# A change to a kernel

A Trainium2 kernel in raw Bass. Each change is traced through the code before it is run; then its result is given, and at the end why.

## The inputs

From the reference program:

~~~python
D_MODEL = 1024
BATCH = 1
SEQ = 512
DEPTH = 2
GRID_W = 64
CTX_LEN = 256
N_MIXERS = 2
N_HEADS = 16
HEAD_DIM = D_MODEL // N_HEADS
NA_KH = 8
NA_KW = 16
SWA_KV_HEADS = 4
SWA_GROUP = N_HEADS // SWA_KV_HEADS
SWA_WINDOW = 128
SWA_BLOCK = 128
D_FF = 4 * D_MODEL
ROPE_BASE = 10000.0
NORM_EPS = 1e-6
NEG_INF = -1e30
N_NA_LAYERS = (DEPTH + 1) // 2
N_SWA_LAYERS = DEPTH // 2
EPS = 1e-6
DA_HEADS = 8
DA_QK_DIM = 64
DA_V_DIM = 2 * DA_QK_DIM
DA_WIDTH = DA_HEADS * DA_V_DIM
Q_BLOCK = 128
ML_HEADS = 4
ML_QK_DIM = 128
ML_V_DIM = 256
ML_WIDTH = ML_HEADS * ML_V_DIM
ML_CHUNK = 128
CONV_WIDTH = 4
SG_GROUPS = 8
SG_CHUNK = 128
SG_WIDTH = 2 * D_MODEL
SG_GROUP_DIM = SG_WIDTH // SG_GROUPS
EVEN_SIZES = (
    DA_HEADS * 2 * DA_QK_DIM,
    DA_HEADS * 2 * DA_QK_DIM,
    DA_WIDTH,
    DA_WIDTH,
    2 * ML_HEADS * ML_QK_DIM,
    ML_WIDTH,
    ML_HEADS,
    ML_HEADS,
    ML_WIDTH,
    ML_WIDTH,
)
EVEN_IN = sum(EVEN_SIZES)
ODD_SIZES = (SG_WIDTH, SG_WIDTH, SG_WIDTH)
def setup_inputs(seed=0):
    out = dict(first_inputs(seed))
    for name, value in second_inputs(seed + 1).items():
        if name != "x":
            out[name + "_2"] = value
    return out
def setup_inputs(seed=0):
    import zlib
    import numpy as np
    out = dict(_drawn_inputs(seed))
    spreads = {}
    factors = {'g_mix': 8.0,
     'g_mlp': 2.837,
     'na_q_gain': 8.0,
     'na_k_gain': 8.0,
     'na_rpb': 8.0,
     'swa_q_gain': 8.0,
     'swa_k_gain': 8.0,
     'swa_sink': 8.0,
     'l0_b_igate_2': 64.0,
     'l0_conv_b_2': 28.59,
     'l0_lambda_q1_2': 18.622,
     'l0_lambda_k1_2': 3.608,
     'l0_lambda_q2_2': 3.496,
     'l0_lambda_k2_2': 200.0,
     'l1_sg_norm_g_2': 29.44,
     'l0_pre_g_2': 3.869,
     'l0_b_fgate_2': 3.567,
     'l0_da_head_g_2': 8.0,
     'l0_ml_head_g_2': 8.0,
     'l0_post_g_2': 6.79,
     'l1_pre_g_2': 4.105,
     'l1_b_spatial_2': 7.535,
     'l1_post_g_2': 7.058}
    for name, (base, spread) in spreads.items():
        noise = np.random.default_rng([zlib.crc32(name.encode()), seed]).standard_normal(out[name].shape)
        drawn = base * np.exp(spread * noise) if base else spread * noise
        out[name] = __import__('jax').numpy.asarray(drawn.astype(out[name].dtype))
    for name, factor in factors.items():
        out[name] = (out[name] * factor).astype(out[name].dtype)
    return out
~~~

## The kernel

This version passes the check below. Parts that the changes do not touch are left out, as marked.

~~~python
from contextlib import ExitStack
import numpy as np
import concourse.bass as bass
from concourse import mybir
ALU = mybir.AluOpType
ACT = mybir.ActivationFunctionType
F32 = mybir.dt.float32
F32R = mybir.dt.float32r
AX_X = mybir.AxisListType.X
P = 128
DM = 1024
KT = DM // P
LAT = 512
CTX = 256
TOK = LAT + CTX
HEADS = 16
DH = 64
PAIRS = HEADS // 2
# ... lines 19 to 23 left out
GRID_H, LOC = 8, 256
# ... lines 25 to 43 left out
CONST_COLS = [("ident", P), ("ones", P), ("halves", P), ("swap", P), ("cos", LAT), ("sin", LAT),
# ... lines 45 to 53 left out
        self.sem, self.base = sem, CREDIT
    def plan(self, before=(), body=(), rounds=0, after=()):
# ... lines 56 to 60 left out
    def at(self, name, i=None, back=0):
        before, body, after = self.parts
        if name in before:
            return self.base + before.index(name) + 1
        if name in after:
            return self.base + len(before) + len(body) * self.rounds + after.index(name) + 1
        const = self.base + len(before) + body.index(name) + 1 - back * len(body)
        return i * len(body) + const
    def so_far(self, i=None):
        before, body, _ = self.parts
# ... lines 71 to 83 left out
        before, body, _ = self.parts
# ... lines 85 to 110 left out
def allocate(nc, ctx):
# ... lines 112 to 116 left out
    m.sem = sem
# ... lines 118 to 125 left out
    m.cst = sb("cst_sb", [P, CST["swap"][1]])
# ... lines 127 to 130 left out
    m.bank = ctx.enter_context(nc.psum_tensor("bank", [P, 8, 512], F32))
# ... lines 132 to 135 left out
    m.A, m.D, m.G, m.E = (Steps(sem(x)) for x in
                          ("scalar_steps", "vector_steps", "gpsimd_steps", "tensor_steps"))
# ... lines 138 to 147 left out
    def spent(name, n):
        m.counted[name][1] += n
    m.shared, m.spent = shared, spent
# ... lines 151 to 156 left out
def cst(m, name):
    a, b = CST[name]
    return m.cst[:, a:b]
# ... lines 160 to 184 left out
        ins = eng.tensor_tensor(m.wl[:, s, w], m.raw[:, s, w], m.wh[:, s, w].bitcast(F32), ALU.subtract)
# ... lines 186 to 211 left out
def keep_busy(pe, m, out, n):
    for _ in range(n):
        pe.matmul(out, cst(m, "ones"), m.cst[:, 0:LAT], start=True, stop=True)
# ... lines 215 to 242 left out
class Stats:
# ... lines 244 to 262 left out
    def sum(self, pe, outs):
        pe.wait_ge(*self.added(5))
        for x, part in enumerate((self.acc, self.sq[0], self.sq[1])):
            if x:
                pe.wait_ge(*self.squared(5 + x))
            for out, cut in outs:
                ins = pe.matmul(out, cst(self.m, "ones"), cut(part), start=(x == 0), stop=(x == 2))
# ... lines 270 to 281 left out
class Norm:
# ... lines 283 to 299 left out
    def pe(self, pe):
        m, D = self.m, self.m.D
        pe.wait_ge(D.sem, D.at(f"n_add{KT - 1}"))
        for a, b, _ in spans(self.tok):
            ins = pe.matmul(m.lin[0][:, a:b], cst(m, "ones"), self.acc[:, a:b], start=True, stop=True)
# ... lines 305 to 312 left out
class Ahead:
    def __init__(self, m, first, second, slots):
# ... lines 315 to 317 left out
        for s in range(2):
            m.spent(f"ahead_in{s}", 16 * len(self.loads[s]))
        m.spent("ahead_hi", slots)
        m.spent("ahead_lo", slots)
# ... lines 322 to 342 left out
        ins = eng.tensor_tensor(m.wl[:, s, w], m.raw[:, s, w], m.wh[:, s, w].bitcast(F32), ALU.subtract)
# ... lines 344 to 353 left out
class Apply:
    def __init__(self, m, rstd, tok, gain, shift, tmp, by_columns=False):
# ... lines 356 to 359 left out
        for x in ("scaled", "high", "low"):
            m.spent("norm_" + x, len(self.items))
# ... lines 362 to 366 left out
    def act(self, act, first=0, last=None):
        m = self.m
        for n, (k, a, b, w) in list(enumerate(self.items))[first:last]:
# ... lines 370 to 426 left out
def prologue(nc, m):
    A, D, E = m.A, m.D, m.E
    FIRST = 8
    with ExitStack() as ctx:
# ... lines 431 to 445 left out
        with nc.Block() as block:
            @block.sync
            def _(sp):
                sp.dma_start(m.vec[:, :], m.in_vec).then_inc(vec_in, 16)
                sp.dma_start(m.cst[:, :], m.in_cst[:, 0:CST["swap"][1]]).then_inc(m.small_in, 16)
# ... lines 451 to 472 left out
            def _(pe):
# ... lines 474 to 486 left out
                pe.matmul(m.bank[:, 5, 0:2], cst(m, "ones"), m.misc[:, 2:4], start=True,
# ... lines 488 to 494 left out
            def _(dve):
# ... lines 496 to 508 left out
                dve.tensor_reduce(m.sel[:, :], cst(m, "ident").rearrange("p (g c) -> p c g", g=4)[:, 0:2, :], AX_X,
# ... lines 510 to 516 left out
                for n, (name, f) in enumerate((("q_na", DH ** -0.5), ("q_swa", DH ** -0.5),
# ... lines 518 to 544 left out
class Modulation:
# ... lines 546 to 553 left out
    def half(i, j):
        return (4 + 6 * i + j), 26 + 3 * i + (0, 0, 1, 2, 2, 1)[j], (0, 1, 0, 0, 1, 1)[j]
# ... lines 556 to 563 left out
        m, at = self.m, self.step
# ... lines 565 to 578 left out
    def turn(self, pe, out, place):
        for t in range(2):
            for x in range(2):
                q = (2 * t + x) * P
                ins = pe.transpose(out[:, q:q + P], self.acc[:, place, x, t * P:t * P + P], cst(self.m, "ident"))
# ... lines 584 to 592 left out
    def columns(self, pe, out, place):
        for t in range(2):
            for x in range(2):
                ins = pe.matmul(out[:, 2 * t + x:2 * t + x + 1], self.acc[:, place, x, t * P:t * P + P],
                                cst(self.m, "ones")[:, 0:1], start=True, stop=True)
        return ins
def mlp_stage(nc, m, layer, tok, rstd, first, second):
# ... lines 600 to 602 left out
    with ExitStack() as ctx:
# ... lines 604 to 642 left out
        with nc.Block() as block:
            @block.sync
            def _(sp):
                if ada:
# ... lines 647 to 650 left out
                    def modulation(i, j):
                        h, chunk, part = ada.half(i, j)
# ... lines 653 to 811 left out
            def _(dve):
# ... lines 813 to 840 left out
                def modulation(i, j):
                    h, chunk, part = ada.half(i, j)
# ... lines 843 to 847 left out
                def added(name, i, out, chunks):
                    dve.wait_ge(E.sem, E.at(name, i))
                    for x, c in enumerate(chunks):
# ... lines 851 to 908 left out
class Attention:
    def __init__(self, sb, m, units, s_sb, sink=None, kn="kn", v_step="e_v"):
        self.m, self.units, self.s_sb, self.sink, self.kn, self.v_step = m, units, s_sb, sink, kn, v_step
        n = len(units)
        self.n = n
        self.per = n // len({u["head"] for u in units})
# ... lines 915 to 919 left out
        for u in range(n):
# ... lines 921 to 927 left out
            e += [f"pt{u}"]
            self.order.append((f"pt{u}", (u + 1) % 2, "A"))
# ... lines 930 to 936 left out
    def near(self, u):
        return self.units[u]["near"]
# ... lines 939 to 949 left out
    def soft(self, act, i, u):
        m, A, st = self.m, self.m.A, self.stat[:, u, :]
        act.wait_ge(m.D.sem, m.D.at(("mn" if self.sink is not None else "m") + str(u), i))
        act.wait_ge(*self.two_back(m.E, "pt", u, i))
# ... lines 954 to 962 left out
    def act(self, act, i, banks, pt_copies, y_rows, yh, y_tok, between):
        m, A = self.m, self.m.A
        self.soft(act, i, 0)
        for u in range(self.n):
            if u + 1 < self.n:
                self.soft(act, i, u + 1)
            act.wait_ge(m.E.sem, m.E.at(f"pt{u}", i))
            own(act, A, i)
            for dst, src in pt_copies(u, m.lin[banks.buffer(f"pt{u}")]):
# ... lines 972 to 984 left out
        bank, st = m.lin[2 + u % 2], self.stat[:, u, :]
# ... lines 986 to 1045 left out
        bank, near = m.lin[2 + u % 2], self.near(u)
# ... lines 1047 to 1051 left out
    def pe(self, pe, i, banks, query, keys, weigh):
# ... lines 1053 to 1055 left out
        for u in range(self.n):
# ... lines 1057 to 1059 left out
            freed = banks.freed(f"pt{u}", i)
# ... lines 1061 to 1064 left out
            out = m.lin[banks.buffer(f"pt{u}")]
            for n, c in enumerate(cols):
                ins = pe.transpose(out[:, n * P:n * P + P], self.e[:, u % 2, c:c + P], cst(m, "ident"))
            ins.then_inc(*m.E.mark(f"pt{u}"))
# ... lines 1069 to 1076 left out
        ins = dve.scalar_tensor_tensor(out=m.h[:, n, a:b], in0=m.lin[buffer][:, a:b],
                                       scalar=m.mod[:, layer, gate, n, w:w + 1], in1=m.h[:, n, a:b],
                                       op0=ALU.mult, op1=ALU.add)
    ins.then_inc(*m.D.mark(f"e_{name}"))
PER_UNIT = ("scored", "turned", "weighed", "maxed", "exped", "copied", "inverted", "normed")
class Count:
    def __init__(self, sem, base=0):
        self.sem, self.base = sem, base
    def at(self, n):
        return self.sem, self.base + n
# ... lines 1087 to 1098 left out
def na_stage(nc, m):
    A, D, E = m.A, m.D, m.E
    QK, NEAR = 3, 4
    with ExitStack() as ctx:
# ... lines 1103 to 1109 left out
        e = sb("e", [P, 2, LOC + CTX])
        pt = sb("pt", [P, 2, LOC + CTX])
        stat = sb("stat", [P, 2, 16])
        norm = Apply(m, m.rstd, TOK, lambda k, w: m.gsc[:, 0, 0, k, w:w + 1],
                     lambda k, w: m.mod[:, 0, 0, k, w:w + 1],
                     [pt[:, 0, :], pt[:, 1, :], s_sb[:, :, :].rearrange("p h n -> p (h n)")], by_columns=True)
        after = Stats(m, (qkn[:, 0, 0, :], qkn[:, 0, 1, :]), qkn[:, 1, 0, :], m.rstd[:, :])
# ... lines 1117 to 1123 left out
        scored, turned, weighed, maxed, exped, copied, inverted, normed = (m.shared(n) for n in PER_UNIT)
# ... lines 1125 to 1137 left out
        fill = {f: n for n, f in enumerate(fills)}
        projected, summed_sq = (0, 1, 3), (2, 4, 5)
        chunk_at, c = {}, 8
        for n, at in ((3, (1, 3)), (4, (7,)), (5, (9,)), (6, (12,)), (7, (14,)), (8, (17,)), (9, (19,)), (10, (22,)),
                      (11, (24,)), (12, (27,)), (13, (29,)), (14, (32, 33)), (15, (34, 36))):
# ... lines 1143 to 1162 left out
        use = {x: n for n, x in enumerate(order)}
# ... lines 1164 to 1172 left out
        def half(hd):
            return slice(DH * hd, DH * hd + DH)
        WHOLE, UPPER, LOWER = slice(0, P), slice(0, DH), slice(DH, P)
# ... lines 1176 to 1186 left out
        with nc.Block() as block:
# ... lines 1188 to 1258 left out
            def _(act):
# ... lines 1260 to 1273 left out
                def rstd(i, p):
                    n = use["qk", i, summed_sq[p]]
                    act.wait_ge(*lin.ready(n))
                    act.activation(sq[:, p, :], lin.out(n), ACT.Ln, bias=m.misc[:, 0:1],
                                   scale=1.0 / DH).then_inc(lin.free[n % 2].sem)
# ... lines 1279 to 1295 left out
                def exps(G):
# ... lines 1297 to 1299 left out
                    if G:
                        act.wait_ge(*turned.at(G))
                    if t < NEAR:
# ... lines 1303 to 1305 left out
                        for hd in range(2):
                            ins = act.activation(e[:, hd, LOC:LOC + CTX], s[:, hd, LOC:LOC + CTX], ACT.Exp,
                                                 bias=st[:, 4 + hd:5 + hd], accum_out=st[:, 10 + hd:11 + hd])
                    else:
                        for hd in range(2):
                            for c in range(2):
                                q = 2 * hd + c
                                ins = act.activation(e[:, hd, c * CTX:c * CTX + CTX],
                                                     s[:, hd, c * CTX:c * CTX + CTX], ACT.Exp,
                                                     bias=st[:, 4 + q:5 + q], accum_out=st[:, 8 + q:9 + q])
                    ins.then_inc(exped.sem)
                def copy(G):
                    i, t = groups[G]
                    act.wait_ge(*turned.at(G + 1))
                    if G:
                        act.wait_ge(*weighed.at(G))
                    act.activation(pt[:, :, :], banks(G), ACT.Copy).then_inc(copied.sem)
                def high_y(G):
# ... lines 1324 to 1328 left out
                    else:
                        ins = act.activation(yh[:, i % 4, LAT:TOK], banks(G)[:, 0, 0:CTX], ACT.Copy)
# ... lines 1331 to 1345 left out
                for G, (i, t) in enumerate(groups):
# ... lines 1347 to 1377 left out
            def _(dve):
                def normalise_qk(i, p):
# ... lines 1380 to 1384 left out
                    else:
                        for x in range(2):
                            y, c = qk_part(i, p)[:, x, :], slice(x * CTX, x * CTX + CTX)
# ... lines 1388 to 1390 left out
                def maximum(G):
# ... lines 1392 to 1404 left out
                    dve.tensor_reduce(st[:, 2:4], s[:, :, LOC:LOC + CTX], AX_X, ALU.max, negate=True)
# ... lines 1406 to 1413 left out
                def normalise(G):
# ... lines 1415 to 1417 left out
                    if t < NEAR:
# ... lines 1419 to 1422 left out
                        for hd in range(2):
                            x = e[:, hd, local(t).start:LOC + CTX]
                            ins = dve.tensor_scalar(x, x, st[:, 12 + hd:13 + hd], None, ALU.mult)
                    else:
                        dve.reciprocal(st[:, 12:16], st[:, 8:12]).then_inc(inverted.sem)
                        dve.wait_ge(*inverted.at(G + 1))
                        for q in range(4):
                            x = e[:, q // 2, q % 2 * CTX:q % 2 * CTX + CTX]
                            ins = dve.tensor_scalar(x, x, st[:, 12 + q:13 + q], None, ALU.mult)
                    ins.then_inc(normed.sem)
                def low_y(G):
# ... lines 1434 to 1438 left out
                    else:
                        hi, lo = (y[:, i % 4, LAT:TOK] for y in (yh, yl))
                        o = banks(G)[:, 0, 0:CTX]
                    dve.tensor_tensor(lo, o, hi.bitcast(F32), ALU.subtract).then_inc(set_free.sem)
                def gated(j, x):
# ... lines 1444 to 1446 left out
                    for u in range(3):
# ... lines 1448 to 1454 left out
                        else:
                            for k in (2 * x, 2 * x + 1):
                                ins = dve.scalar_tensor_tensor(
                                    out=m.h[:, k, LAT:TOK], in0=lin.out(n)[:, k % 2 * CTX:k % 2 * CTX + CTX],
# ... lines 1459 to 1466 left out
                for G, (i, t) in enumerate(groups):
# ... lines 1468 to 1499 left out
            def _(pe):
# ... lines 1501 to 1517 left out
                def qk(i, p):
# ... lines 1519 to 1525 left out
                    for x in ((p,) if p < 2 else (0, 1)):
                        a, b = (0, LAT) if p < 2 else (LAT, TOK)
                        o = out if p < 2 else out[:, x * CTX:x * CTX + CTX]
# ... lines 1529 to 1535 left out
                def sums(i, p):
# ... lines 1537 to 1539 left out
                    pe.matmul(lin.out(n), cst(m, "halves"), sq[:, p, :], start=True, stop=True).then_inc(lin_done.sem)
# ... lines 1541 to 1553 left out
                def output(j, x):
# ... lines 1555 to 1560 left out
                    for u in range(3):
                        n = use["wo", j, 3 * x + u]
                        pe.wait_ge(*lin.before(n))
                        for k in ((2 * x + u,) if u < 2 else (2 * x, 2 * x + 1)):
                            a, b = (0, LAT) if u < 2 else (LAT, TOK)
                            o = lin.out(n) if u < 2 else lin.out(n)[:, k % 2 * CTX:k % 2 * CTX + CTX]
# ... lines 1567 to 1572 left out
                def scores(G):
# ... lines 1574 to 1580 left out
                    if t < NEAR:
                        c = slice(t * P, t * P + P)
                        a, b = (GRID_H * x for x in NA_KEYS[t])
                        for o, keys in ((local(t), slice(a, b)), (slice(LOC, LOC + CTX), slice(LAT, TOK))):
                            for hd in range(2):
                                r = half(hd)
                                ins = pe.matmul(s[:, hd, o], q[r, c], k[r, keys], start=True, stop=True)
                    else:
                        for c in range(2):
                            for hd in range(2):
                                r = half(hd)
                                ins = pe.matmul(s[:, hd, c * CTX:c * CTX + CTX], q[r, LAT + c * P:LAT + c * P + P],
                                                k[r, LAT:TOK], start=True, stop=True)
                    ins.then_inc(scored.sem)
                def turn(G):
# ... lines 1596 to 1598 left out
                    for hd in range(2):
                        if t < NEAR:
                            for b, ((x, y), _, _) in enumerate(LOCAL[t]):
                                pe.transpose(s[0:y - x, hd, b * P:b * P + P], e[:, hd, x:y], cst(m, "ident"))
                            for x in (LOC, LOC + P):
                                ins = pe.transpose(s[:, hd, x:x + P], e[:, hd, x:x + P], cst(m, "ident"))
                        else:
                            for b in range(2):
                                for c in range(2):
                                    o = (2 * b + c) * P
                                    ins = pe.transpose(s[:, hd, o:o + P],
                                                       e[:, hd, c * CTX + b * P:c * CTX + b * P + P], cst(m, "ident"))
                    ins.then_inc(turned.sem)
                def weigh(G):
                    i, t = groups[G]
                    s, vp = banks(G), v[:, i // 2 % 2, :, i % 2 * P:i % 2 * P + P]
                    pe.wait_ge(*copied.at(G + 1))
# ... lines 1616 to 1618 left out
                    if t < NEAR:
                        blocks = [(tile, keys) for _, tile, keys in LOCAL[t]] + [(4, WHOLE), (5, WHOLE)]
                        for b, (tile, keys) in enumerate(blocks):
                            for hd in range(2):
                                r = half(hd)
                                ins = pe.matmul(s[r, 0, 0:P], vp[keys, tile, r], pt[keys, hd, b * P:b * P + P],
                                                start=(b == 0), stop=(b == 3))
                    else:
                        for b in range(2):
                            for hd in range(2):
                                r = half(hd)
                                ins = pe.matmul(s[r, 0, 0:CTX], vp[:, 4 + b, r], pt[:, hd, b * CTX:b * CTX + CTX],
# ... lines 1631 to 1641 left out
                for G, (i, t) in enumerate(groups):
# ... lines 1643 to 1685 left out
        for name in PER_UNIT:
            m.spent(name, len(groups))
    finish_stage(m, 3 * PAIRS, 0)
    return after
def key_loads(m, at):
    out = []
    for g in range(KV_HEADS):
        part = slice(g % 2 * DH, g % 2 * DH + DH)
# ... lines 1694 to 1696 left out
def swa_stage(nc, m, rstd_u):
    A, D, E = m.A, m.D, m.E
    TILES, PRE = 4, N_ADA + 3 * PAIRS + 32
    with ExitStack() as ctx:
        sb = scratch(nc, ctx, m)
        v = sb("v", [P, 6, KV_HEADS * DH])
# ... lines 1703 to 1708 left out
        e = sb("e", [P, 2, 3 * P + 1 + CTX])
        pt = sb("pt", [P, 3, LAT])
        stat = sb("stat", [P, 2, 16])
        norm = Apply(m, rstd_u, TOK, lambda k, w: m.gsc[:, 1, 0, k, w:w + 1],
                     lambda k, w: m.mod[:, 1, 0, k, w:w + 1], [pt[:, n, :] for n in range(3)] + [e[:, n, 0:LAT] for n in range(2)])
        after = late_stats(m)
# ... lines 1715 to 1723 left out
        scored, turned, weighed, maxed, exped, copied, inverted, normed = (m.shared(n) for n in PER_UNIT)
# ... lines 1725 to 1734 left out
        fill = {f: n for n, f in enumerate(fills)}
        slot = {f: n % 2 for n, f in enumerate(fills)}
# ... lines 1737 to 1754 left out
        use = {x: n for n, x in enumerate(order)}
# ... lines 1756 to 1759 left out
        units = [(i, t) for i in range(PAIRS) for t in range(TILES)]
# ... lines 1761 to 1765 left out
        def width(f, p):
            return CTX if f[0] == "kk" and p else LAT
        def key_half(g, hd, cols):
            return kt[half(hd), g // 2 * 2 + (g % 2 ^ hd), cols]
# ... lines 1770 to 1777 left out
        def half(hd):
            return slice(DH * hd, DH * hd + DH)
# ... lines 1780 to 1782 left out
        def context_scores(s, t, hd):
            return s[:, hd, CTX:LAT] if near(t)[2] == CTX else s[:, 2, hd * CTX:hd * CTX + CTX]
        with nc.Block() as block:
            @block.sync
            def _(sp):
                def load(f):
# ... lines 1789 to 1795 left out
                    else:
                        for g in range(KV_HEADS):
                            sp.dma_start(m.raw[:, s, g * KT * DH:(g + 1) * KT * DH],
                                         m.stream[PRE + 3 * g + 1, :, KT * P:KT * (P + DH)]).then_inc(
# ... lines 1800 to 1814 left out
            def _(pool):
                for n, f in list(enumerate(fills))[2:]:
# ... lines 1817 to 1820 left out
            def _(act):
# ... lines 1822 to 1832 left out
                    act.activation(sq_of(f, p), out, ACT.Square).then_inc(squared.sem)
                    act.activation(x_of(f, p), out, ACT.Copy,
                                   scale=col(m, f[0][0] + "_swa")).then_inc(lin.free[n % 2].sem)
                def rstd(f, p):
                    n = use[f + (total_of[p],)]
                    act.wait_ge(*lin.ready(n))
                    t = sq_of(f, p)
                    act.activation(t, lin.out(n)[:, 0:width(f, p)], ACT.Ln, bias=m.misc[:, 0:1], scale=1.0 / DH).then_inc(
                        lin.free[n % 2].sem)
                    act.wait_ge(*lin.read(n))
                    act.activation(t, t, ACT.Exp, scale=-0.5).then_inc(rstd_done.sem)
                def spread_keys(j):
                    act.wait_ge(*roped.at(item["kk", j] + 2))
                    act.activation(kt[half(0), 2 * j + 1, :], kt[half(1), 2 * j, :], ACT.Copy)
                    act.activation(kt[half(1), 2 * j + 1, :], kt[half(0), 2 * j, :], ACT.Copy).then_inc(spread.sem)
                def values(p):
                    n = use["vv", 0, p]
                    act.wait_ge(*lin.ready(n))
                    act.wait_ge(*roped.at(2))
                    act.activation(v[:, 2 * p:2 * p + 2, :].rearrange("p t n -> p (t n)"), lin.out(n),
                                   ACT.Copy).then_inc(lin.free[n % 2].sem)
                def exps(G):
                    i, t = units[G]
# ... lines 1856 to 1862 stand in the diff
                    for hd in range(2):
                        ins = act.activation(e[:, hd, 3 * P + 1:3 * P + 1 + CTX], context_scores(s, t, hd), ACT.Exp,
                                             bias=st[:, 4 + hd:5 + hd], accum_out=st[:, 10 + hd:11 + hd])
                    ins.then_inc(exped.sem)
# ... lines 1867 to 1881 stand in the diff
                    act.activation(yh[:, i % 4, t * P:t * P + P], banks(G)[:, 2, 0:P], ACT.Copy).then_inc(y_high.sem)
                norm.act(act, 0, KT + 2)
                square(("q", 0), 0)
                square(("q", 0), 1)
                norm.act(act, KT + 2)
                square(("kk", 0), 0)
                rstd(("q", 0), 0)
                high(("vv", 0))
                square(("kk", 0), 1)
                rstd(("q", 0), 1)
                rstd(("kk", 0), 0)
                values(0)
                rstd(("kk", 0), 1)
                spread_keys(0)
                values(1)
                exps(0)
                values(2)
                for G, (i, t) in enumerate(units):
                    b = beside[i]
                    copy(G)
                    if G + 1 < len(units):
                        exps(G + 1)
                    if t == 0 and b[0] in ("kk", "q"):
# ... lines 1905 to 1925 left out
            def _(dve):
# ... lines 1927 to 1943 left out
                def maximum(G):
                    i, t = units[G]
# ... lines 1946 to 1954 left out
                    c = s[:, 0:2, CTX:LAT] if w == CTX else s[:, 2, :].rearrange("p (h n) -> p h n", h=2)
# ... lines 1956 to 1965 left out
                def normalise(G):
                    i, t = units[G]
# ... lines 1968 to 1973 left out
                    for hd in range(2):
                        y = e[:, hd, 3 * P - w:3 * P + 1 + CTX]
                        ins = dve.tensor_scalar(y, y, st[:, 12 + hd:13 + hd], None, ALU.mult)
                    ins.then_inc(normed.sem)
                def low_y(G):
                    i, t = units[G]
# ... lines 1980 to 1997 left out
                for G, (i, t) in enumerate(units):
                    b = beside[i]
                    if G + 1 < len(units):
# ... lines 2001 to 2009 left out
                    if G + 1 < len(units):
# ... lines 2011 to 2026 left out
            def _(pe):
# ... lines 2028 to 2071 left out
                def sums(f, p):
# ... lines 2073 to 2075 left out
                    pe.matmul(lin.out(n)[:, 0:width(f, p)], cst(m, "halves"), sq_of(f, p), start=True, stop=True).then_inc(lin_done.sem)
                def swaps(f, p):
# ... lines 2078 to 2080 left out
                    pe.matmul(lin.out(n), cst(m, "swap"), x_of(f, p), start=True, stop=True).then_inc(lin_done.sem)
                def values(p):
# ... lines 2083 to 2088 left out
                    for a in range(2):
                        o = lin.out(n)[:, a * CTX:a * CTX + CTX].rearrange("p (g n) -> p g n", g=KV_HEADS)
# ... lines 2091 to 2109 left out
                def scores(G):
                    i, t = units[G]
                    s, g = banks(G), i // 2
                    a, b, w, _ = near(t)
                    if t == 0:
                        pe.wait_ge(*(roped.at(i % 2 + 1) if g == 0 else roped.at(item["q", g] + i % 2 + 1)))
                        if i % 4 == 0:
                            pe.wait_ge(*spread.at(i // 4 + 1))
                    q, c = qt[:, g % 2, i % 2, :], slice(t * P, t * P + P)
                    A_, B_ = half(0), half(1)
                    pe.matmul(s[:, 0, 0:w], q[A_, c], key_half(g, 0, slice(a, b)), start=True, stop=True)
                    pe.matmul(s[:, 1, 0:w], q[B_, c], key_half(g, 1, slice(a, b)), start=True, stop=True)
                    if w == CTX:
                        pe.matmul(context_scores(s, t, 0), q[A_, c], key_half(g, 0, slice(LAT, TOK)), start=True, stop=True)
                        pe.matmul(context_scores(s, t, 1), q[B_, c], key_half(g, 1, slice(LAT, TOK)), start=True,
                                  stop=True).then_inc(scored.sem)
                    else:
                        if G >= 2:
                            pe.wait_ge(*set_free[G % 2].at(G // 2))
                        pe.matmul(context_scores(s, t, 0), q[A_, c], key_half(g, 0, slice(LAT, TOK)), start=True,
                                  stop=True).then_inc(first_ctx.sem)
                        pe.wait_ge(*first_ctx.at(2 * i + (t == 2) + 1))
                        pe.matmul(context_scores(s, t, 1), q[B_, c], key_half(g, 1, slice(LAT, TOK)), start=True,
                                  stop=True).then_inc(scored.sem)
                def turn(G):
# ... lines 2135 to 2166 stand in the diff
                keys(0, 0)
                sums(("q", 0), 0)
                swaps(("q", 0), 0)
                keys(0, 1)
                sums(("q", 0), 1)
                swaps(("q", 0), 1)
                sums(("kk", 0), 0)
                swaps(("kk", 0), 0)
                values(0)
                sums(("kk", 0), 1)
                values(1)
                scores(0)
                scores(1)
                values(2)
                for G, (i, t) in enumerate(units):
                    b = beside[i]
                    turn(G)
                    if t < 2 and b[0] == "q":
                        queries(b[1], t)
                    if t < 2 and b[0] == "kk":
                        keys(b[1], t)
                    if t == 2 and b[0] in ("kk", "q"):
                        swaps(b, 0)
                        sums(b, 1)
                    if t == 3 and b[0] == "q":
                        swaps(b, 1)
                    if b[0] == "wo" and i in (3, 5):
                        output(b[1], 2 * t)
                        output(b[1], 2 * t + 1)
                    if b[0] == "wo" and i in (6, 7):
                        output(b[1], 4 * (i - 6) + t)
                    weigh(G)
                    if t == 1 and b[0] in ("kk", "q"):
                        sums(b, 0)
                    if G + 2 < len(units):
                        scores(G + 2)
                for k in range(KT):
                    output(3, k)
# ... lines 2205 to 2211 stand in the diff
    dve.wait_ge(m.E.sem, m.E.at(name, i))
    own(dve, m.D, i)
    dve.tensor_tensor(m.y[:, n, :], m.lin[buffer][:, 0:LAT], m.y[:, n, :],
                      ALU.add).then_inc(*m.D.mark(f"e_{name}"))
def diff_stage(nc, m, rstd_u):
    A, D, E = m.A, m.D, m.E
    H, TILES, PRE = 8, 4, N_ADA + 3 * PAIRS + 32 + 3 * KV_HEADS + 32
    m.y = m.ctx.enter_context(nc.sbuf_tensor("y_sum", [P, KT, LAT], F32))
    with ExitStack() as ctx:
        sb = scratch(nc, ctx, m)
        causal = sb("causal", [P, LAT])
        qk = sb("qk", [P, 2, 2, LAT])
        v = sb("v", [P, 2, TILES, 2 * P])
        z, gate = sb("z", [P, 2, LAT]), sb("gate", [P, 2, LAT])
        s_sb, e, pt = sb("s", [P, 2, LAT]), sb("e", [P, 2, LAT]), sb("pt", [P, LAT])
        stat = sb("stat", [P, 2, 8])
        o, sq = sb("o", [P, LAT]), sb("sq", [P, LAT])
        yh, yl = sb("y_hi", [P, 4, LAT], F32R), sb("y_lo", [P, 4, LAT], F32R)
        norm = Apply(m, rstd_u, LAT, lambda k, w: col(m, "pre0")[:, k:k + 1], None,
                     [t[:, n, :] for t in (z, gate) for n in range(2)])
        def count(name):
            return Count(m.sem("diff_" + name))
        chunk_in = [count("chunk_in0"), count("chunk_in1")]
# ... lines 2235 to 2237 left out
        scored, turned, weighed, maxed, exped, copied, inverted, normed = (m.shared(n) for n in PER_UNIT)
# ... lines 2239 to 2254 left out
        fill = {f: n for n, f in enumerate(fills)}
# ... lines 2256 to 2272 left out
        use = {x: n for n, x in enumerate(order)}
# ... lines 2274 to 2276 left out
        for n, f in list(enumerate(fills))[2:]:
            total[n % 2] += 16 * (1 if f[0] == "qk" else 2)
            landings[f] = total[n % 2]
        units = [(i, t) for i in range(H) for t in range(TILES)]
# ... lines 2281 to 2286 left out
        def half(c):
            return slice(DH * c, DH * c + DH)
        with nc.Block() as block:
# ... lines 2290 to 2323 left out
            def _(act):
# ... lines 2325 to 2330 left out
                def query(i):
                    n = use["q", i]
                    act.wait_ge(*lin.ready(n))
                    act.activation(qk[:, i % 2, 0, :], lin.out(n), ACT.Copy, scale=DH ** -0.5).then_inc(
# ... lines 2335 to 2351 left out
                def exps(G):
                    i, t = units[G]
                    st, w = stat[:, G % 2, :], (t + 1) * P
                    act.wait_ge(*maxed.at(G + 1))
                    if G:
                        act.wait_ge(*turned.at(G))
# ... lines 2358 to 2361 left out
                def copy(G):
                    i, t = units[G]
                    act.wait_ge(*turned.at(G + 1))
                    if G:
                        act.wait_ge(*weighed.at(G))
                    act.activation(pt[:, 0:(t + 1) * P], banks(G)[:, 0, 0:(t + 1) * P], ACT.Copy).then_inc(copied.sem)
# ... lines 2368 to 2397 left out
                for G, (i, t) in enumerate(units):
# ... lines 2399 to 2402 left out
                    if G + 1 < len(units):
# ... lines 2404 to 2452 left out
            def _(dve):
                def maximum(G):
                    i, t = units[G]
# ... lines 2456 to 2465 left out
                def combine(G):
                    i, t = units[G]
# ... lines 2468 to 2509 left out
                for G, (i, t) in enumerate(units):
# ... lines 2511 to 2516 left out
                    if G + 1 < len(units):
# ... lines 2518 to 2549 left out
            def _(pe):
# ... lines 2551 to 2601 left out
                def sums(i):
# ... lines 2603 to 2605 left out
                    pe.matmul(lin.out(n), cst(m, "ones"), sq[:, :], start=True, stop=True).then_inc(lin_done.sem)
# ... lines 2607 to 2618 left out
                def scores(G):
                    i, t = units[G]
# ... lines 2621 to 2624 left out
                    for c in range(2):
                        r = half(c)
# ... lines 2627 to 2629 left out
                def turn(G):
                    i, t = units[G]
                    pe.wait_ge(*normed.at(G + 1))
                    for b in range(t + 1):
                        ins = pe.transpose(banks(G)[:, 0, b * P:b * P + P], e[:, 0, b * P:b * P + P], cst(m, "ident"))
                    ins.then_inc(turned.sem)
                def weigh(G):
                    i, t = units[G]
                    pe.wait_ge(*copied.at(G + 1))
# ... lines 2639 to 2643 left out
                    for b in range(t + 1):
                        ins = pe.matmul(o_bank(i)[:, t * P:t * P + P], v[:, i // 2 % 2, b, i % 2 * P:i % 2 * P + P],
                                        pt[:, b * P:b * P + P], start=(b == 0), stop=(b == t))
# ... lines 2647 to 2653 left out
                for G, (i, t) in enumerate(units):
# ... lines 2655 to 2691 left out
                    if G + 2 < len(units):
# ... lines 2693 to 2700 left out
        for name in PER_UNIT:
            m.spent(name, len(units))
# ... lines 2703 to 2707 left out
def mlstm_stage(nc, m, loaded):
    A, D, E = m.A, m.D, m.E
    H, NC, PRE = 4, LAT // P, N_ADA + 3 * PAIRS + 32 + 3 * KV_HEADS + 32 + 24
    with ExitStack() as ctx:
# ... lines 2712 to 2763 left out
        fill = {f: n for n, f in enumerate(fills)}
# ... lines 2765 to 2777 left out
        use = {y: n for n, y in enumerate(order)}
# ... lines 2779 to 2785 left out
        with nc.Block() as block:
            @block.sync
            def _(sp):
# ... lines 2789 to 2792 left out
                for n, (kind, i) in enumerate(fills):
# ... lines 2794 to 2949 left out
            def _(dve):
# ... lines 2951 to 3065 left out
                for a in (0, 32):
                    ins = dve.tensor_copy(pick[a:a + H, :, :],
                                          cst(m, "ident")[a:a + H, a:a + H][:, :, None].broadcast_to([H, H, P]))
# ... lines 3069 to 3162 left out
            def _(pe):
# ... lines 3164 to 3198 left out
                def gate_columns():
# ... lines 3200 to 3203 left out
                    for a, src in enumerate((gi, gf)):
                        for c in range(NC):
                            at = (a * NC + c) * H
                            pe.transpose(lin.out(n)[:, at:at + H], src[:, c * P:c * P + P], cst(m, "ident")[0:H, 0:H])
# ... lines 3208 to 3211 left out
                def keys_turned(i):
# ... lines 3213 to 3215 left out
                    for c in range(NC):
                        t = slice(c * P, c * P + P)
                        ins = pe.transpose(lin.out(n)[:, t], qk[:, 1, t], cst(m, "ident"))
# ... lines 3219 to 3255 left out
                def sums(i):
# ... lines 3257 to 3259 left out
                    for j in range(2):
                        ins = pe.matmul(lin.out(n), cst(m, "ones"), sq[:, 2 * j:2 * j + 2, :], start=(j == 0), stop=(j == 1))
# ... lines 3262 to 3310 left out
        for s in range(2):
            m.spent(f"chunk_in{s}", 16 * len(range(2 + s, len(fills), 2)))
        for name in ("chunk_hi", "chunk_lo"):
            m.spent(name, len(fills) - 1)
        m.spent("lin_done", len(order) - 1)
        for b in range(8):
            m.spent(f"lin_free{b}", len(range(b, len(order) - 1, 8)))
        for name, n in (("small", 48), ("squared", H), ("rooted", H), ("z_act", 2 * H), ("y_done", H), ("y_high", H)):
            m.spent(name, n)
    finish_stage(m, 5 * H, 0)
    return post
def odd_stage(nc, m, post0, out):
    NC, G, GD, PRE = LAT // P, 8, 256, N_ADA + 3 * PAIRS + 32 + 3 * KV_HEADS + 32 + 24 + 20
    with ExitStack() as ctx:
# ... lines 3325 to 3350 left out
        fill = {f: n for n, f in enumerate(fills)}
# ... lines 3352 to 3357 left out
        use = {x: n for n, x in enumerate(order)}
# ... lines 3359 to 3367 left out
        with nc.Block() as block:
# ... lines 3369 to 3558 left out
            def _(pe):
# ... lines 3560 to 3562 left out
                def values(h):
# ... lines 3564 to 3569 left out
                    for x in range(2):
                        ks = range(x * KT // 2, (x + 1) * KT // 2)
                        if h:
                            pe.wait_ge(*lower(2 * h + x))
                        if h == 0:
                            for k in ks:
# ... lines 3576 to 3580 left out
                        else:
                            for c in range(NC):
# ... lines 3583 to 3585 left out
                                for k in ks:
# ... lines 3587 to 3623 left out
                for k in range(KT):
                    pe.wait_ge(*squared.at(k + 1))
                    ins = pe.matmul(lin.out(use["sum",]), cst(m, "ones"), sq[k], start=(k == 0), stop=(k == KT - 1))
# ... lines 3627 to 3668 left out
def weight_stream(x):
# ... lines 3670 to 3687 left out
    for g in range(KV_HEADS):
        a, b, kv = 4 * DH * g, 4 * DH * (g + 1), DM + DH * g
        out.append(columns(w, [(a, b)]))
        out.append(np.concatenate([columns(w, [(kv, kv + DH), (kv, kv + DH)]),
                                   columns(w, [(kv + KV_HEADS * DH, kv + KV_HEADS * DH + DH)])], axis=1))
# ... lines 3693 to 3712 left out
    for n, c in enumerate(out):
        whole[n, :, 0:c.shape[1]] = c
    return whole
def vectors(x):
# ... lines 3717 to 3720 left out
    def padded(*cols):
        out = np.zeros((P, len(cols)), np.float32)
        for n, a in enumerate(cols):
# ... lines 3724 to 3742 left out
def constants():
    p = np.arange(P)
    ident = np.eye(P)
    halves = (p[:, None] // DH == p[None, :] // DH)
# ... lines 3747 to 3752 left out
    where = np.where((p % DH // 32)[:, None] == 0, (t // GRID_W)[None, :], (t % GRID_W)[None, :])
# ... lines 3754 to 3759 left out
    parts = dict(ident=ident, ones=np.ones((P, P)), halves=halves, swap=swap, cos=np.cos(ang),
# ... lines 3761 to 3770 left out
    both = np.concatenate([full[:, :, 1:15], full[:, :, 0:14]], axis=1)
    return np.ascontiguousarray(both.reshape(HEADS, P, 14 * GRID_W), np.float32)
def kernel(**inputs):
# ... lines 3774 to 3779 left out
    for at, cols in ((0, w[:, 0:4]), (32, w[:, 4:8])):
        w_gate[:, :, at:at + 4] = cols.reshape(KT, P, 4).transpose(1, 0, 2)
    w_gate = w_gate.reshape(P, KT * P)
    arrays = {
        "stream": weight_stream(x),
        "vec": vectors(x),
        "cst": constants(),
# ... lines 3787 to 3793 left out
    ins = [nc.dram_tensor(n, a.shape, mybir.dt.from_np(a.dtype), kind="ExternalInput").ap()
           for n, a in arrays.items()]
# ... lines 3796 to 3800 left out
~~~

## The check

Each version is built for the chip and then run in the instruction-level simulator with its race detector on. The run must end, and the outputs must be finite and agree with the reference within bounds. A version can fail by a data race, a semaphore race, a deadlock, NaN or inf, wrong values, a read of memory that it has not written, or a refusal by the build. The simulator fills memory that was never written with NaN and refuses most reads of bytes that still belong to an earlier tile.

## Change 1, to the kernel above

~~~diff
--- before.py
+++ after.py
@@ -1856,7 +1856,7 @@
                     s, st, w = banks(G), stat[:, G % 2, :], near(t)[2]
                     act.wait_ge(*maxed.at(G + 1))
                     if G:
-                        act.wait_ge(*turned.at(G))
+                        act.wait_ge(*turned.at(2 * G))
                     for hd in range(2):
                         act.activation(e[:, hd, 3 * P - w:3 * P + 1], s_sb[:, hd, 3 * P - w:3 * P + 1], ACT.Exp,
                                        bias=st[:, 4 + hd:5 + hd], accum_out=st[:, 8 + hd:9 + hd])
@@ -1867,15 +1867,17 @@
                 def copy(G):
                     i, t = units[G]
                     s, w = banks(G), near(t)[2]
-                    act.wait_ge(*turned.at(G + 1))
+                    act.wait_ge(*turned.at(2 * G + (2 if w == CTX else 1)))
                     if G:
                         act.wait_ge(*weighed.at(G))
+                    near_part = (pt[:, 0:2, 0:w], s[:, 0:2, 0:w])
                     if w == CTX:
-                        ins = act.activation(pt[:, 0:2, :], s[:, 0:2, :], ACT.Copy)
+                        act.activation(*near_part, ACT.Copy).then_inc(copied.sem)
+                        act.activation(pt[:, 0:2, CTX:LAT], s[:, 0:2, CTX:LAT], ACT.Copy).then_inc(copied.sem)
                     else:
-                        act.activation(pt[:, 0:2, 0:w], s[:, 0:2, 0:w], ACT.Copy)
-                        ins = act.activation(pt[:, 2, :], s[:, 2, :], ACT.Copy)
-                    ins.then_inc(copied.sem)
+                        act.activation(pt[:, 2, :], s[:, 2, :], ACT.Copy).then_inc(copied.sem)
+                        act.wait_ge(*turned.at(2 * G + 2))
+                        act.activation(*near_part, ACT.Copy).then_inc(copied.sem)
                 def high_y(G):
                     i, t = units[G]
                     act.wait_ge(*weighed.at(G + 1))
@@ -2135,32 +2137,44 @@
                     i, t = units[G]
                     s, w = banks(G), near(t)[2]
                     pe.wait_ge(*normed.at(G + 1))
-                    for hd in range(2):
-                        for b in range(w // P):
-                            pe.transpose(s[:, hd, b * P:b * P + P], e[:, hd, 3 * P - w + b * P:4 * P - w + b * P],
-                                         cst(m, "ident"))
-                        for b in range(2):
-                            ins = pe.transpose(context_scores(s, t, hd)[:, b * P:b * P + P],
-                                               e[:, hd, 3 * P + 1 + b * P:4 * P + 1 + b * P], cst(m, "ident"))
-                    ins.then_inc(turned.sem)
+                    def near_blocks():
+                        for hd in range(2):
+                            for b in range(w // P):
+                                ins = pe.transpose(s[:, hd, b * P:b * P + P],
+                                                   e[:, hd, 3 * P - w + b * P:4 * P - w + b * P], cst(m, "ident"))
+                        ins.then_inc(turned.sem)
+                    def context_blocks():
+                        for hd in range(2):
+                            for b in range(2):
+                                ins = pe.transpose(context_scores(s, t, hd)[:, b * P:b * P + P],
+                                                   e[:, hd, 3 * P + 1 + b * P:4 * P + 1 + b * P], cst(m, "ident"))
+                        ins.then_inc(turned.sem)
+                    if w != CTX:
+                        context_blocks()
+                    near_blocks()
+                    if w == CTX:
+                        context_blocks()
                 def weigh(G):
                     i, t = units[G]
                     s, g = banks(G), i // 2
                     a, b, w, _ = near(t)
-                    pe.wait_ge(*copied.at(G + 1))
+                    pe.wait_ge(*copied.at(2 * G + 1))
                     if w == CTX and G >= 2:
                         pe.wait_ge(*set_free[G % 2].at(G // 2))
                     if G == 0:
                         pe.wait_ge(*lin.read(use["vv", 0, 1]))
                         pe.wait_ge(*lin.read(use["vv", 0, 2]))
                     n = w // P
-                    for k in range(n + 2):
+                    ks = [*range(n), n, n + 1] if w == CTX else [n, n + 1, *range(n)]
+                    for x, k in enumerate(ks):
+                        if x == 2:
+                            pe.wait_ge(*copied.at(2 * G + 2))
                         tile = a // P + k if k < n else 4 + k - n
                         for hd in range(2):
                             p = pt[:, hd, k * P:k * P + P] if k < n or w == CTX else pt[
                                 :, 2, hd * CTX + (k - n) * P:hd * CTX + (k - n + 1) * P]
-                            ins = pe.matmul(s[half(hd), 2, 0:P], v[:, tile, g * DH:g * DH + DH], p, start=(k == 0),
-                                            stop=(k == n + 1))
+                            ins = pe.matmul(s[half(hd), 2, 0:P], v[:, tile, g * DH:g * DH + DH], p, start=(x == 0),
+                                            stop=(x == n + 1))
                     ins.then_inc(weighed.sem)
                 keep_busy(pe, m, lin.out(0), 2)
                 queries_first()
@@ -2205,7 +2219,7 @@
                 after.sum(pe, [(m.bank[:, 2, :], lambda t: t)])
                 keep_busy(pe, m, m.bank[:, 3, :], 2)
         for name in PER_UNIT:
-            m.spent(name, len(units))
+            m.spent(name, len(units) * (2 if name in ("turned", "copied") else 1))
     finish_stage(m, 3 * KV_HEADS, 0)
     return after
 def add_y(dve, m, buffer, n, name, i):
~~~

### Trace

1. The diff, in order.
 - `exps`: the wait guarding `e` goes from `turned.at(G)` to `turned.at(2 * G)`.
 - `copy`: two activations, each incrementing `copied`; the order depends on `w`. Touches PSUM set `banks(G)` and `pt`.
 - `turn`: transposes are grouped into near and context blocks, each incrementing `turned`; context goes first when `w != CTX`.
 - `weigh`: waits `copied.at(2 * G + 1)`, then `copied.at(2 * G + 2)` at x == 2; tile order `ks` and the `start`/`stop` conditions change.
 - Tail: `m.spent` is doubled for `turned` and `copied`.

2. Geometry. `near(t)` itself is left out. The `first_ctx` index `2 * i + (t == 2) + 1` fires twice per pair, so t = 1 and 2 are the wide tiles. Their width is 384 by the `3 * P` layout of `e`; t = 0 and 3 have w = 256 = CTX. For w = 256, near scores occupy columns 0:256 and context 256:512 of planes 0 and 1. For w = 384, near takes 0:384 of planes 0 and 1 and context fills all 512 columns of plane 2. Each plane is one 2 KiB bank. The `weigh` output is plane 2, columns 0:128, in both cases.

3. Counts on `turned`. Each `turn(G)` adds exactly two. G = 0 gives 1, 2; G = 1 gives 3, 4; G = 17 gives 35, 36; G = 31 gives 63, 64. `exps(G)` overwrites `e`, so it needs all of `turn(G-1)`, whose second increment is 2(G-1)+2 = 2G. For G = 1 that is 2, for G = 31 it is 62. The wait covers both blocks.

4. Could the first `turned` increment fire before the transposes it stands for finish? It is attached to the last transpose of its group. The Trainium skill's TensorE page states that matmuls start and end in program order, and a PE transpose is a matmul in transpose mode. Each increment therefore covers its whole group and everything issued earlier.

5. `copy`, w = 256, G = 0: `turned.at(2)` waits for both groups. The first activation reads `s[:, 0:2, 0:256]`, the second `s[:, 0:2, 256:512]`. PE is not writing planes 0 and 1 then, since `turn(0)` has finished. Intervening `queries`, `keys` and similar work uses `lin` buffers, as before. The two `pt` destinations are disjoint, and together they equal the old `pt[:, 0:2, :]`.

6. `copy`, w = 384, G = 1: `turned.at(3)` means context is turned, so ACT reads plane 2 while PE may still transpose into planes 0 and 1. Does this meet in a bank? The PSUM page sets the conflict per bank and quadrant; plane 2 is a different bank. ACT reads planes 0 and 1 only after `turned.at(4)`. That overlap is clean.

7. Does writing plane 2 first in the wide `turn` hit an older reader? Context scores there are read by `maximum` before `maxed`, and by the context activations in `exps` before `exped`. `turn` waits `normed.at(G + 1)`; normalising changes what `exps(G)` wrote. The DVE wait inside `normalise` is left out, but the old transpose into the same plane needed that same chain. The older `high_y`/`low_y` reads of plane 2 from G-2 are closed by `set_free[G % 2].at(G // 2)` in wide `scores`.

8. `weigh`, w = 256: `copied.at(2 * G + 1)` covers the near part. PE writes plane 2 while ACT may read planes 0 and 1 at columns 256:512. Different banks again. The `set_free` wait for G >= 2 remains before that write, and the `lin.read` waits for G = 0 remain too. PE reads `pt[:, hd, 0:256]` while ACT writes `pt[:, 0:2, 256:512]`, which are disjoint bytes. At x == 2, k = 2 and the wait `copied.at(2 * G + 2)` precedes the context slices.

9. `weigh`, w = 384: n = 3 and `ks` = [3, 4, 0, 1, 2]. The first wait, for G = 1, is `copied.at(3)`: the plane 2 copy. Overwriting `s[half(hd), 2, 0:P]` happens only afterwards. k = 3, 4 read `pt[:, 2, hd*256 + 0:128]` and `+128:256`, with value tiles 4 and 5. At x == 2, `copied.at(4)` covers `pt[:, 0:2, 0:384]`, after which k = 0..2 read tiles `a // P + k`. Every key tile is used once with its own weights.

10. Does the accumulation survive the reordering? `start=(x == 0)` holds for the first matmul of each head; `stop=(x == n + 1)` is x = 4 wide and x = 3 narrow, the last index in each list. By the PSUM page the clear acts on written quadrants. Head 0 writes partitions 0-63 and head 1 writes 64-127, so head 1's clear leaves head 0's bits alone. Both contract over all 128 partitions, so no two row tiles meet in the bank.

11. Reuse of `pt` and of the banks. `copy(G + 1)` waits `weighed.at(G + 1)`, put on the last matmul of `weigh(G)`, and it precedes both of its activations. `scores(G + 2)` overwrites the planes of G. It follows `weigh(G)` on PE, which has by then passed `copied.at(2 * G + 2)`, so both ACT reads are done. At G = 31 that value is 64, and 32 units times 2 gives 64.

12. Deadlock? `turn(G)` issues both groups without a wait between them, so ACT's mid-copy wait for 2G + 2 needs nothing from `weigh`. `weigh` waits for two copies that ACT issues before `exps(G + 1)`. No cycle appears. Both semaphores have a single incrementing engine, and ACT runs in strict order. A value of 2G + 1 can only come from the first activation.

13. Next stage. `diff_stage` takes the same shared counters; its `turned.at(G + 1)` counts from the accumulated base. The base grows by 64 for `turned` and `copied` and by 32 for the others, matching steps 3 and 11. `na_stage` runs on its unchanged accounting.

14. Operands: PSUM-to-SBUF ACT copies on fp32, with matching shapes [P,2,w], [P,2,256] and [P,512]. Nested-function `ins` is assigned before use. DVE bodies are partly left out; no printed line there waits on the two doubled counters in this stage.

15. Weighing: the riskiest new access is the wide `weigh` overwriting plane 2 while near weights are still being copied. `copied.at(2 * G + 1)` after the plane 2 activation closes it, and the x == 2 wait closes the `pt` reads. No printed line leads to a fault, so the forecast is that the check is passed. The remaining doubt lies in the unprinted waits.

Verdict before the run: it passes the check (chance of passing: 91 in 100).

### Result

The version passed the check. It also gave the right result on a Trainium2 chip.

## Why change 1 passed

A near version failed with a data race:

~~~text
PsumBankConflict: PSUM bank conflict (core 0): PE WRITE(bank) and the earlier Activation READ(bank) both use PSUM bank 7, partitions 0-31, and nothing orders them: the earlier instruction is Activation instruction #595 and engine PE is only synchronized with Activation instructions through #594.
Prior Instruction I-8710 : ACT Activation wait:S[late_turned]>=44 out=[dt.float32@pt_4_set+1024:[[1536, 128], [1, 512]]] in=[dt.float32@bank_set+3584:[[4096, 128], [1, 512]], 0, 1, 0] func=ActivationFunctionType.Copy  update:S[late_copied]++1
[cut]
~~~

From that version to this one:

~~~diff
--- before.py
+++ after.py
@@ -1871,8 +1871,12 @@
                     if G:
                         act.wait_ge(*weighed.at(G))
-                    act.activation(pt[:, 0:2, 0:w], s[:, 0:2, 0:w], ACT.Copy).then_inc(copied.sem)
-                    act.wait_ge(*turned.at(2 * G + 2))
-                    c = (pt[:, 0:2, CTX:LAT], s[:, 0:2, CTX:LAT]) if w == CTX else (pt[:, 2, :], s[:, 2, :])
-                    act.activation(*c, ACT.Copy).then_inc(copied.sem)
+                    near_part = (pt[:, 0:2, 0:w], s[:, 0:2, 0:w])
+                    if w == CTX:
+                        act.activation(*near_part, ACT.Copy).then_inc(copied.sem)
+                        act.activation(pt[:, 0:2, CTX:LAT], s[:, 0:2, CTX:LAT], ACT.Copy).then_inc(copied.sem)
+                    else:
+                        act.activation(pt[:, 2, :], s[:, 2, :], ACT.Copy).then_inc(copied.sem)
+                        act.wait_ge(*turned.at(2 * G + 2))
+                        act.activation(*near_part, ACT.Copy).then_inc(copied.sem)
                 def high_y(G):
                     i, t = units[G]
@@ -2134,14 +2138,21 @@
                     s, w = banks(G), near(t)[2]
                     pe.wait_ge(*normed.at(G + 1))
-                    for hd in range(2):
-                        for b in range(w // P):
-                            ins = pe.transpose(s[:, hd, b * P:b * P + P],
-                                               e[:, hd, 3 * P - w + b * P:4 * P - w + b * P], cst(m, "ident"))
-                    ins.then_inc(turned.sem)
-                    for hd in range(2):
-                        for b in range(2):
-                            ins = pe.transpose(context_scores(s, t, hd)[:, b * P:b * P + P],
-                                               e[:, hd, 3 * P + 1 + b * P:4 * P + 1 + b * P], cst(m, "ident"))
-                    ins.then_inc(turned.sem)
+                    def near_blocks():
+                        for hd in range(2):
+                            for b in range(w // P):
+                                ins = pe.transpose(s[:, hd, b * P:b * P + P],
+                                                   e[:, hd, 3 * P - w + b * P:4 * P - w + b * P], cst(m, "ident"))
+                        ins.then_inc(turned.sem)
+                    def context_blocks():
+                        for hd in range(2):
+                            for b in range(2):
+                                ins = pe.transpose(context_scores(s, t, hd)[:, b * P:b * P + P],
+                                                   e[:, hd, 3 * P + 1 + b * P:4 * P + 1 + b * P], cst(m, "ident"))
+                        ins.then_inc(turned.sem)
+                    if w != CTX:
+                        context_blocks()
+                    near_blocks()
+                    if w == CTX:
+                        context_blocks()
                 def weigh(G):
                     i, t = units[G]
@@ -2155,6 +2166,7 @@
                         pe.wait_ge(*lin.read(use["vv", 0, 2]))
                     n = w // P
-                    for k in range(n + 2):
-                        if k == n:
+                    ks = [*range(n), n, n + 1] if w == CTX else [n, n + 1, *range(n)]
+                    for x, k in enumerate(ks):
+                        if x == 2:
                             pe.wait_ge(*copied.at(2 * G + 2))
                         tile = a // P + k if k < n else 4 + k - n
@@ -2162,6 +2174,6 @@
                             p = pt[:, hd, k * P:k * P + P] if k < n or w == CTX else pt[
                                 :, 2, hd * CTX + (k - n) * P:hd * CTX + (k - n + 1) * P]
-                            ins = pe.matmul(s[half(hd), 2, 0:P], v[:, tile, g * DH:g * DH + DH], p, start=(k == 0),
-                                            stop=(k == n + 1))
+                            ins = pe.matmul(s[half(hd), 2, 0:P], v[:, tile, g * DH:g * DH + DH], p, start=(x == 0),
+                                            stop=(x == n + 1))
                     ins.then_inc(weighed.sem)
                 keep_busy(pe, m, lin.out(0), 2)
~~~

The easiest place to break is wide `weigh`. Its output `s[half(hd), 2, 0:P]` is in plane 2, where wide tiles also hold their turned context. ACT must finish reading that plane before the first matmul writes it. In the passing version, `copy` runs `act.activation(pt[:, 2, :], s[:, 2, :], ACT.Copy).then_inc(copied.sem)` first, so `pe.wait_ge(*copied.at(2 * G + 1))` covers it. The near-part copy may still run, but it reads planes 0 and 1, which are other banks.

The near version copied the near part first and plane 2 second, with the same first wait in `weigh`. Its message shows a 512-column ACT read at `bank_set+3584`, which is 7 × 512, so bank 7. The destination is `pt_4_set+1024`, plane 2 of `pt`. PE was ordered only through #594, likely the near copy, while #595 was the plane 2 read. The PE write is likely the first wide `weigh` matmul of head 0. The PSUM page of the Trainium skill gives the rule: two engines on one bank and quadrant must be ordered. Narrow tiles copy only planes 0 and 1, so near-first order is safe there. `ks` and `x == 2` match the matmuls to the new copy order, and `start=(x == 0)` keeps the clear first.

The trace in hindsight. The forecast was right. Step 9 decided it, with the bank separation of steps 6 and 8; step 15 named the same access and its wait. The recount agrees: `turned` and `copied` reach 64 over 32 units, wide order is [3, 4, 0, 1, 2], and the wait before overwriting `e` is 2G. Steps 2, 7, 13 and 14 rest partly on left-out lines: `near`, the DVE bodies, the release of `set_free`, and the shared counters. The simulator pass settles the doubts of steps 7 and 13 about ordering and counter bases for the checker. The right result on the chip is separate evidence.

To carry over. When one PSUM copy is split so that matmuls can start after its first part, check that the first part releases the bank that those matmuls write, separately for each tile width. Check that the accumulation order and `start` follow the new copy order.
